# A change to a kernel

A Trainium2 kernel in Tile. Each change is traced through the code before it is run; then its result is given, and at the end why.

## The inputs

From the reference program:

~~~python
D_MODEL = 1024
BATCH = 1
SEQ = 256
DEPTH = 2
GRID_W = 64
CTX_LEN = 256
EPS = 1e-6
N_MOD = 6
ATTN_HEADS = 8
ATTN_KV_HEADS = 2
HEAD_DIM = 64
AXIS_DIM = HEAD_DIM // 2
ROPE_THETA = 10000.0
Q_BLOCK = 128
SSM_HEADS = 8
SSM_HEAD_DIM = 64
SSM_D_INNER = SSM_HEADS * SSM_HEAD_DIM
SSM_GROUPS = 2
SSM_STATE = 64
SSM_CONV_W = 3
SSM_CHUNK = 128
SSM_CONV_DIM = SSM_D_INNER + 2 * SSM_GROUPS * SSM_STATE
Q_DIM = ATTN_HEADS * HEAD_DIM
KV_DIM = ATTN_KV_HEADS * HEAD_DIM
IDX_K = Q_DIM
IDX_V = IDX_K + KV_DIM
IDX_Z = IDX_V + KV_DIM
IDX_XBC = IDX_Z + SSM_D_INNER
IDX_DT = IDX_XBC + SSM_CONV_DIM
IN_PROJ_DIM = IDX_DT + 2 * SSM_HEADS
MIX_OUT_DIM = Q_DIM + SSM_D_INNER
SC_CONV_W = 3
FFN_HIDDEN = -(-(8 * D_MODEL) // (3 * 256)) * 256
N_EVEN = (DEPTH + 1) // 2
N_ODD = DEPTH // 2
DEPTH_2 = 1
HG_HEADS = 4
HG_HEAD_DIM = 128
HG_WIDTH = HG_HEADS * HG_HEAD_DIM
DN_HEADS = 4
DN_HEAD_DIM = 128
DN_WIDTH = DN_HEADS * DN_HEAD_DIM
MIX_WIDTH = HG_WIDTH + DN_WIDTH
HG_CHUNK = 32
def setup_inputs(seed=0):
    out = dict(first_inputs(seed))
    for name, value in second_inputs(seed + 1).items():
        if name != "x":
            out[name + "_2"] = value
    return out
def setup_inputs(seed=0):
    import zlib
    import numpy as np
    out = dict(_drawn_inputs(seed))
    spreads = {}
    factors = {'ctx': 2.712,
     'hy_q_norm': 8.0,
     'hy_k_norm': 8.0,
     'hy_conv_b': 5.29,
     'hy_d_skip': 5.712,
     'hy_ssm_norm': 3.952,
     'ctx_2': 4.111,
     'c_ctx_2': 6.227,
     'norm1_w_2': 8.0,
     'norm2_w_2': 5.552,
     'hg_norm_w_2': 8.0,
     'dn_norm_w_2': 8.0,
     'b_group_2': 8.0,
     'b_expert_2': 53.019,
     'final_norm_w_2': 7.98}
    for name, (base, spread) in spreads.items():
        noise = np.random.default_rng([zlib.crc32(name.encode()), seed]).standard_normal(out[name].shape)
        drawn = base * np.exp(spread * noise) if base else spread * noise
        out[name] = jnp.asarray(drawn.astype(out[name].dtype))
    for name, factor in factors.items():
        out[name] = (out[name] * factor).astype(out[name].dtype)
    return out
~~~

## The kernel

This version passes the check below. Parts that the changes do not touch are left out, as marked.

~~~python
# ... lines 1 to 4 stand in the diff
from concourse import mybir
from concourse._compat import with_exitstack
F32 = mybir.dt.float32
F32R = mybir.dt.float32r
U32 = mybir.dt.uint32
I32 = mybir.dt.int32
AF = mybir.ActivationFunctionType
ALU = mybir.AluOpType
AX = mybir.AxisListType
PSUM = bass.MemoryType.PSUM
DRAM = bass.MemoryType.DRAM
P = 128
D = 1024
KT = D // P
# ... lines 19 to 29 left out
_CST = [
    ("ident", 128), ("us", 128), ("ones", 128), ("sel", 128), ("iota", 64), ("pow2", 16),
# ... lines 32 to 45 left out
_SHAPES = {
    "x": (256, D), "ctx": (256, D), "ctx_2": (256, D), "ada_w": (2, D, 6 * D),
    "ffn_w_gate": (2, D, 2816), "ffn_w_up": (2, D, 2816), "ffn_w_down": (2, 2816, D),
    "hy_w_in": (D, 2064), "hy_w_out": (D, D), "sc_w_in": (D, 3 * D), "sc_w_out": (D, D),
    "w_mod_2": (D, 6 * D), "w_in_2": (D, 4624), "w_out_2": (D, D),
    "w_gate_2": (16, D, 512), "w_up_2": (16, D, 512), "w_down_2": (16, 512, D),
}
def _constants():
# ... lines 54 to 59 left out
    put("ident", s == t)
# ... lines 61 to 66 left out
    row, col = np.floor(tok / 64), tok % 64
# ... lines 68 to 82 left out
    put("iota", np.broadcast_to(t[:, :64] + 1, (P, 64)))
    put("pow2", np.broadcast_to(2.0 ** np.arange(16)[None, :], (P, 16)))
    return c
def _pack(inputs):
# ... lines 87 to 108 left out
    out["cols"] = np.ascontiguousarray(np.concatenate([cols[n] for n, _ in _COLS], axis=1))
    rows = {
# ... lines 111 to 115 left out
    out["rows"] = np.ascontiguousarray(np.concatenate([rows[n].reshape(1, -1) for n, _ in _ROWS], axis=1))
    out["bias"] = np.ascontiguousarray(
        np.concatenate([a["ada_b"], a["b_mod_2"]], axis=0).reshape(3, 3, 4, 512))
    out["cst"] = _constants()
    return out
@with_exitstack
def tile_model(ctx: ExitStack, tc: tile.TileContext, aps: dict, out: bass.AP, dbg=None):
    nc = tc.nc
    stop = (dbg or {}).get("stop")
    cp = ctx.enter_context(tc.tile_pool(name="cp", bufs=1))
# ... lines 126 to 132 stand in the diff
    rows_sb = stp.tile([P, _RW], F32, name="rows_sb")
    cst = (cp.tile([P, _SA], F32, name="cst"), stp.tile([P, _SW - _SA], F32, name="cst2"))
    nc.sync.dma_start(cols_sb, aps["cols"])
    nc.sync.dma_start(cst[0], aps["cst"][:, :_SA])
    nc.sync.dma_start(cst[1], aps["cst"][:, _SA:])
    nc.gpsimd.dma_start(rows_sb, aps["rows"].to_broadcast([P, _RW]))
    def col(n):
        o, w = _COFF[n]
        return cols_sb[:, o:o + w]
# ... lines 142 to 144 left out
    def cs(n):
        o, w = _SOFF[n]
        return cst[0][:, o:o + w] if o < _SA else cst[1][:, o - _SA:o - _SA + w]
    ident, ones = cs("ident"), cs("ones")
    tagsel = ["A"]
    psum = {}
    pst = ctx.enter_context(ExitStack())
# ... lines 152 to 155 left out
    banks(A=5, F=2, G=1)
    def bank(name="b", tag=None):
        t = tag or tagsel[0]
        return psum["pool"].tile([P, 512], F32, tag=t, name=name, bufs=psum["tags"][t])
    side = []
    rate = [1]
    def pool(name):
        return tc.tile_pool(name=name, bufs=1, side="right" if tagsel[0] == "F" else "left")
    def pump(n=1):
        for _ in range(n):
# ... lines 166 to 168 left out
            for _ in range(len(side)):
                g = side.pop(0)
                try:
                    r = next(g)
                    side.append(g)
                    if r != "idle":
                        break
                except StopIteration:
                    break
            tagsel[0] = "A"
    def drain():
# ... lines 180 to 186 stand in the diff
        mm(o, l[1], r[0], False, stop)
    def f32(a):
        return a.bitcast(F32)
    cidx = [0]
    def evict(o, i):
        cidx[0] += 1
        if cidx[0] % 2:
            nc.scalar.copy(o, i)
        else:
            nc.vector.tensor_copy(o, i)
    def split_to(hi, lo, src):
        nc.scalar.copy(hi, src)
        nc.vector.tensor_sub(lo, src, f32(hi))
    def raw_tile(src, a, n):
        raw = ring.tile([P, 2048], F32, tag="raw", name="raw", bufs=NRAW)
# ... lines 202 to 204 left out
    def wsplit(raw, a, n):
        r = 1024 // n
        out = []
        for k0 in range(0, a, r):
            m = min(r, a - k0)
            hl = ring.tile([P, 2, 1024], F32R, tag="whl", name="whl", bufs=NHL)
            hi, lo = [hl[:, i, :m * n].rearrange("p (a n) -> p a n", a=m) for i in range(2)]
# ... lines 212 to 218 left out
    def wsrc(w, k0, nk, c0, n):
        return w[k0 * P:(k0 + nk) * P, c0:c0 + n].rearrange("(a p) n -> p a n", p=P)
    negh = cp.tile([P, 64], F32, name="negh")
    nc.gpsimd.memset(negh, -0.5)
    def rsq(o, i, scale, eps, shape=None):
        nc.gpsimd.tensor_scalar(o, i, scale, eps, op0=ALU.mult, op1=ALU.add)
        n = 1
        for s in o.shape[1:]:
            n *= s
        e = negh[:o.shape[0], :n]
        if len(o.shape) == 3:
            e = e.rearrange("p (a b) -> p a b", a=o.shape[1])
        nc.gpsimd.tensor_tensor(o, o, e, op=ALU.pow)
    S = [stp.tile([P, 2, 4, P], F32, name=n) for n in ("Shg", "Sdn")]
    gvs = ctx.enter_context(ExitStack())
    gvp = gvs.enter_context(tc.tile_pool(name="gv", bufs=1, side="right"))
    csil = {}
    for s, (a, b) in (("1", ("c1", "c1c")), ("2", ("c2", "c2c"))):
        t = gvp.tile([P, KT, 32], F32, name="csil" + s)
        nc.gpsimd.memset(t, 0.0)
        nc.scalar.activation(t[:, :, 0], col(a), AF.Silu)
        nc.scalar.activation(t[:, :, 1], col(b), AF.Silu)
# ... lines 241 to 248 left out
    def gemv(m, s):
        w, cn = MATS[m]
        o = bank("gv", "G")
        bs = gvp.tile([4, 512], F32, tag="gvb", name="gvb", bufs=1)
        nc.gpsimd.dma_start(bs, aps["bias"][m, s])
        for kt in range(KT):
            raw = ring.tile([P, 2048], F32, tag="raw", name="raw", bufs=NRAW)
# ... lines 256 to 259 left out
        for g in range(4):
            mm(o[32 * g:32 * g + 32, :], cs("sel")[:4, g * 32:(g + 1) * 32], bs, False, True)
        r = gvp.tile([P, 512], F32, tag="gvr", name="gvr", bufs=1)
        nc.scalar.copy(r, o)
        return r
    def gv_cols(r, nr, name):
        t = bank()
        for j in range(4):
            nc.tensor.transpose(t[:, j * P:(j + 1) * P], r[:, j * P:(j + 1) * P], ident)
        v = t.rearrange("p (j g r) -> p r g j", j=4, g=4)
        outs = []
        for i in range(nr):
            c = cp.tile([P, 4, 4], F32, name=f"{name}_{i}")
            nc.vector.tensor_copy(c, v[:, i])
            outs.append(c.rearrange("p g j -> p (g j)"))
# ... lines 275 to 279 left out
    def bc_row(d, gp):
        b = gp.tile([P, D], F32, name="gbc")
        nc.gpsimd.dma_start(b, d.rearrange("a b -> (a b)").unsqueeze(0).to_broadcast([P, D]))
# ... lines 283 to 288 left out
    def mods(m, parts):
        for i in parts:
            r = yield from gemv(m, i)
# ... lines 292 to 299 left out
    def acol(sc, nw, name):
        a = cp.tile([P, 8], F32, name=name)
        nc.vector.scalar_tensor_tensor(a, sc, 1.0, nw, op0=ALU.add, op1=ALU.mult)
        return a
    def rstd_of(x, np_):
        jk = np_.tile([P, D], F32, tag="junk", name="junk", bufs=1)
# ... lines 306 to 308 left out
        rsq(rs, ss, 1.0 / D, EPS)
# ... lines 310 to 315 left out
    def rstd_x():
        rs = sp.tile([P, 2], F32, tag="rs2", name="rs2", bufs=2)
        nc.gpsimd.tensor_add(rs, SSQ[:, :, 0], SSQ[:, :, 1])
        rsq(rs, rs, 1.0 / D, EPS)
        return rs
    def norm_steps(a, sh, hi, lo, src=None, xsplit=None):
        with pool("nrm") as np_:
            if src is None:
                xs, rs = X, rstd_x()
            else:
                xs = []
                rs = sp.tile([P, 2], F32, tag="rs2", name="rs2", bufs=2)
                for b in range(2):
                    x = np_.tile([P, D], F32, tag="xn", name="xn", bufs=2)
                    nc.gpsimd.dma_start(x, src[b * P:(b + 1) * P, :])
                    jk = np_.tile([P, D], F32, tag="junk", name="junk", bufs=1)
                    square_sum(rs[:, b:b + 1], x, jk)
                    xs.append(x)
                rsq(rs, rs, 1.0 / D, EPS)
            dg = []
            for b in range(2):
                dg.append(np_.tile([P, P], F32, name=f"dg{b}"))
                nc.vector.tensor_scalar(dg[b], ident, rs[:, b:b + 1], None, op0=ALU.mult)
            for k in range(KT):
# ... lines 340 to 343 left out
                nc.scalar.activation(h, t[:, :256], AF.Identity, scale=a[:, k:k + 1], bias=sh[:, k:k + 1])
# ... lines 345 to 349 left out
            if xsplit is not None:
                for b in range(2):
                    n = np_.tile([P, D], F32, tag="xn", name="xn", bufs=2)
                    nc.scalar.activation(n, xs[b], AF.Copy, scale=rs[:, b:b + 1])
                    nc.vector.tensor_copy(xsplit[b][0], n)
                    nc.vector.tensor_sub(xsplit[b][1], n, f32(xsplit[b][0]))
    X = [cp.tile([P, D], F32, name=f"x{b}") for b in range(2)]
    for b in range(2):
        nc.gpsimd.dma_start(X[b], aps["x"][b * P:(b + 1) * P, :])
    def residual(b, n, o, g, tp):
        t = tp.tile([P, 512], F32, tag="rt", name="rt", bufs=2)
        nc.vector.tensor_mul(t, o, g[:, n * 512:(n + 1) * 512])
        x = X[b][:, n * 512:(n + 1) * 512]
        nc.vector.tensor_add(x, x, t)
        square_sum(SSQ[:, b, n:n + 1], x, t)
    def out_proj(w, lh, ll, gd, first=None, after=None):
        with tc.tile_pool(name="op", bufs=1) as op:
            g = bc_row(gd, op)
            for n in range(2):
                o = [bank() for _ in range(2)]
                for k0 in (0, 4):
                    wt = first(n) if first is not None and k0 == 0 else wtile(wsrc(w, k0, 4, n * 512, 512), 4, 512)
# ... lines 372 to 377 left out
                    if n and not k0 and after is not None:
# ... lines 379 to 381 left out
            if after is not None:
                after(1, op)
    def dump(name, ap):
        if dbg is not None and name in dbg:
            nc.gpsimd.dma_start(dbg[name], ap)
    def hybrid(begin):
        w = aps["hy_w_in"]
        with ExitStack() as stack:
# ... lines 390 to 394 left out
            with tc.tile_pool(name="nrm0", bufs=1) as np_:
                xT = np_.tile([P, KT, 512], F32, name="xT")
                for s in range(2):
                    xn = []
                    for b in range(2):
                        n = np_.tile([P, D], F32, tag="xn", name="xn", bufs=4)
# ... lines 401 to 428 left out
                t = hs.tile([P, 512], F32, tag="rp", name="cv", bufs=3)
# ... lines 430 to 472 left out
                t = hs.tile([P, 512], F32, tag="rp", name="rp", bufs=3)
# ... lines 474 to 492 left out
                sq = hs.tile([P, 512], F32, tag="rp", name="sq", bufs=3)[:, :P].rearrange("p (h d) -> p h d", h=2)
# ... lines 494 to 524 left out
                sq = hs.tile([P, 8, 64], F32, tag="rp", name="sq", bufs=3)
# ... lines 526 to 555 left out
            at = stack.enter_context(tc.tile_pool(name="at", bufs=1))
# ... lines 557 to 623 left out
    def ssd(hp, xbc, dtT, gy):
# ... lines 625 to 686 left out
        S = {}
# ... lines 688 to 699 left out
        for j in range(4):
            G = {}
            for dr in range(2):
# ... lines 703 to 717 left out
                last = (127, 128)[dr]
# ... lines 719 to 748 left out
        nc.scalar.activation(t, t, AF.Exp, scale=-1.0)
        nc.scalar.activation(t, t, AF.Ln, bias=1.0)
        nc.vector.scalar_tensor_tensor(o, x, 0.0, t, op0=ALU.max, op1=ALU.add)
    def ffn(i, a, sh):
        wg, wu, wd = aps["ffn_w_gate"][i], aps["ffn_w_up"][i], aps["ffn_w_down"][i]
        with tc.tile_pool(name=f"ff{i}", bufs=1) as fp:
# ... lines 755 to 757 left out
            with tc.tile_pool(name=f"fg{i}", bufs=1) as gp:
                ac = [gp.tile([P, D], F32, name=f"ac{b}") for b in range(2)]
                g2 = bc_row(need(f"g2_{i}"), gp)
                chunks = [(c * 512, 512) for c in range(5)] + [(2560, 256)]
                prev = None
                def down(c0, n, th, tl, last):
                    for nh in range(2):
                        o = [bank("do") for _ in range(2)]
                        wt = wtile(wsrc(wd, c0 // P, n // P, nh * 512, 512), n // P, 512)
                        for k in range(n // P):
                            for b in range(2):
                                mm3(o[b], (th[:, k, b * P:(b + 1) * P], tl[:, k, b * P:(b + 1) * P]),
                                    wt[k], k == 0, k == n // P - 1)
                        for b in range(2):
                            v = ac[b][:, nh * 512:(nh + 1) * 512]
                            x = X[b][:, nh * 512:(nh + 1) * 512]
                            if last:
                                residual(b, nh, o[b], g2, gp)
                            elif c0 == 0:
                                nc.scalar.copy(v, o[b])
                            else:
                                nc.vector.tensor_add(v, v, o[b])
                                if c0 == chunks[-2][0]:
                                    nc.vector.tensor_mul(v, v, g2[:, nh * 512:(nh + 1) * 512])
                                    nc.vector.tensor_add(x, x, v)
                for ci, (c0, n) in enumerate(chunks):
                    sl = []
# ... lines 785 to 796 left out
                                t = gp.tile([P, 512], F32, tag=f"sl{b}", name="sl", bufs=1)
# ... lines 798 to 811 left out
                    prev = (c0, n, th, tl)
                down(*prev, True)
    def shortconv(a, sh, g1):
        w = aps["sc_w_in"]
        cw = col("scw").rearrange("p (f j) -> p f j", f=8)
        with tc.tile_pool(name="sc", bufs=1) as sc:
# ... lines 818 to 822 left out
            for fg in range(4):
# ... lines 824 to 845 left out
                yf = y.rearrange("p f t -> p (f t)")
# ... lines 847 to 849 left out
    def final(i):
        with tc.tile_pool(name=f"fn{i}", bufs=1) as fp:
# ... lines 852 to 884 left out
        nc.scalar.activation(lf, lf, AF.Exp, scale=-1.0)
        nc.scalar.activation(lf, lf, AF.Ln, bias=1.0)
        nc.vector.scalar_tensor_tensor(kf, f, 0.0, lf, op0=ALU.max, op1=ALU.add)
        nc.vector.scalar_tensor_tensor(lf, f, 0.0, lf, op0=ALU.min, op1=ALU.subtract)
        nc.scalar.activation(kf, kf, AF.Exp, scale=-1.0)
# ... lines 890 to 962 left out
    def hg_core(A, U, q, v, g, S, mh, ml, res):
        with tc.tile_pool(name="hgl", bufs=1) as hp:
# ... lines 965 to 983 left out
            for lv in range(8):
# ... lines 985 to 1004 left out
                sh = list(abe.shape)
# ... lines 1006 to 1044 left out
    def dn_conv(i, hi, lo, lat, res, dp, hp, bufs):
# ... lines 1046 to 1048 left out
        for o in po:
            raw.append(hp.tile([P, 2, 256], F32, tag="scr", name="raw", bufs=bufs))
            evict(raw[-1], o)
        def taps():
            r = dp.tile([P, 4, 256], F32, tag="q" if i == 0 else "big", name=f"qkv{i}", bufs=1 if i == 0 else 2)
            for j, o in enumerate(raw):
                for f in range(2):
# ... lines 1056 to 1059 left out
                    yv = y.rearrange("p (r c) -> p r c", r=n)
                    ov = o[:, f, :].rearrange("p (r c) -> p r c", r=n)
                    ncl = 256 // n
                    for a in range(3):
                        for b in range(3):
# ... lines 1065 to 1068 left out
                            c0, c1 = max(0, -dc), ncl - max(0, dc)
# ... lines 1070 to 1092 left out
    def dn_core(res, S, lat, dp, both):
# ... lines 1094 to 1096 left out
        with pool("dn") as hp:
# ... lines 1098 to 1176 left out
            def join(cs_, lv):
                m = 1 << lv
                gs = [(c, dr) for c in cs_ for dr in range(2)]
# ... lines 1180 to 1221 left out
            yield from wait("k")
# ... lines 1223 to 1250 left out
            if lat:
                yield from wait("q")
# ... lines 1253 to 1265 left out
            yield from wait("v")
# ... lines 1267 to 1273 left out
            for c in range(2):
                yield from weights(c)
            O = {}
            for step in range(2):
                for dr in range(2):
                    c = step if dr == 0 else 1 - step
                    tk = slice(c * P, (c + 1) * P)
                    zero = not lat and step == 0
                    n = slice(dr * 4, dr * 4 + 4)
# ... lines 1283 to 1287 left out
                    for h in range(4):
                        e = slice(h * P, (h + 1) * P)
                        mm(vp[:, e], Y[c, dr][:, h, :], V[c][:, h, :], True, zero)
                        if not zero:
                            mm(vp[:, e], WT[c][:, 4 * dr + h, :], S[:, dr, h, :], False, True)
# ... lines 1293 to 1295 left out
                    if lat:
                        qs = bank("qs")
                        for h in range(4):
                            mm(qs[:, h * P:(h + 1) * P], res["q"][:, h, tk], S[:, dr, h, :])
# ... lines 1300 to 1302 left out
                        else:
                            for h in range(4):
                                nc.vector.scalar_tensor_tensor(O[c][:, h, :], qs[:, h * P:(h + 1) * P],
                                                               dec[:, 0, c, dr * 4 + h:dr * 4 + h + 1], O[c][:, h, :],
                                                               op0=ALU.mult, op1=ALU.add)
# ... lines 1308 to 1317 left out
                    if zero:
                        nc.scalar.copy(S[:, dr].rearrange("p h e -> p (h e)"), su)
                    else:
                        for h in range(4):
                            n = dr * 4 + h
                            nc.vector.scalar_tensor_tensor(S[:, dr, h, :], S[:, dr, h, :], dec[:, 2, c, n:n + 1],
                                                           su[:, h * P:(h + 1) * P], op0=ALU.mult, op1=ALU.add)
                    yield
            if lat:
                yield from wait("done")
                for c in range(2):
                    head_norm(O[c], res["zg"][c], rq[:, 4 * c:4 * c + 4], sc("hnq"), *res["done"], 4, c)
                    yield
    def mixer2_ctx(Shg, Sdn, a, sh):
        with pool("m2c") as dp:
            res = {}
            with pool("m2ch") as hp:
                hi = hp.tile([P, KT, 256], F32R, name="c_hi")
                lo = hp.tile([P, KT, 256], F32R, name="c_lo")
                yield from norm_steps(a, sh, hi, lo, src=aps["ctx_2"])
                yield from hg_ctx(hi, lo, Shg)
                with pool("m2cs") as sp_:
                    dn_gates(hi, lo, res, dp, sp_)
                    for i in (1, 2):
                        t = yield from dn_conv(i, hi, lo, False, res, dp, sp_, 2)
                        yield from t
            yield from dn_core(res, Sdn, False, dp, False)
    def mixer2(Shg, Sdn, a, sh):
        w = aps["w_in_2"]
        with tc.tile_pool(name="m2", bufs=1) as mp, ExitStack() as right:
            dp = right.enter_context(tc.tile_pool(name="m2d", bufs=1, side="right"))
            zg = [dp.tile([P, 4, P], F32, name=f"zg{b}") for b in range(2)]
            hi = mp.tile([P, KT, 256], F32R, name="l_hi")
            lo = mp.tile([P, KT, 256], F32R, name="l_lo")
            norm_mod(a, sh, hi, lo)
            res = {}
            with tc.tile_pool(name="hgr", bufs=1) as rp:
                hv = rp
                NS = 2
                raw = hg_tiles(rp)
# ... lines 1358 to 1366 left out
                side.append(gates)
# ... lines 1368 to 1370 left out
                side.append(hg_core(*raw, Shg, hi, lo, res))
                qt = run(dn_conv(0, hi, lo, True, res, dp, hv, NS))
                side.append(qt)
# ... lines 1374 to 1376 left out
                side.append(vt)
                run(hg_rest(hi, lo, raw, 1))
                po = run(proj_tok(w, 4096, hi, lo))
                for b, o in enumerate(po):
                    nc.scalar.activation(flat(zg[b]), o, AF.Silu)
                    nc.gpsimd.tensor_mul(zg[b], zg[b], row("dnn").unsqueeze(1).to_broadcast([P, 4, P]))
                res["zg"] = zg
                res["done"] = hi, lo
# ... lines 1385 to 1389 left out
            if stop != "mx2":
                wload.extend(wloader(moes.enter_context(tc.tile_pool(name="mw", bufs=1, side="right"))))
                wload[1](NMW)
            out_proj(aps["w_out_2"], hi, lo, MOD["g1_2"], after=after)
    def router(a, sh):
# ... lines 1395 to 1398 left out
        for k in range(KT):
            mm(o[:, :20], sh[:, k:k + 1].to_broadcast([P, P]), rw[:, k, :], k == 0, k == KT - 1)
# ... lines 1401 to 1403 left out
        rsx = cp.tile([P, 2], F32, name="rsx")
        acc = []
        def after(n, op):
            if n == 0:
                acc.extend([bank("lg", "H") for _ in range(2)])
            for b in range(2):
                t = bank("xT", "F")
                for j in range(4):
                    nc.tensor.transpose(t[:, j * P:(j + 1) * P], X[b][:, (4 * n + j) * P:(4 * n + j + 1) * P], ident)
                xT = op.tile([P, 4, P], F32, tag="xT", name="xT", bufs=2)
                (nc.vector.tensor_copy if b == 1 else nc.scalar.copy)(xT.rearrange("p k t -> p (k t)"), t)
                for j in range(4):
                    mm(acc[b][:, :20], xT[:, j, :], wa[:, 4 * n + j, :], n == 0 and j == 0, n == 1 and j == 3)
            if n == 1:
                nc.gpsimd.tensor_add(rsx, SSQ[:, :, 0], SSQ[:, :, 1])
                rsq(rsx, rsx, 1.0 / D, EPS)
                for b in range(2):
                    nc.vector.scalar_tensor_tensor(lg[:, b, :], acc[b][:, :20], rsx[:, b:b + 1], cb,
                                                   op0=ALU.mult, op1=ALU.add)
        return after, lg, rsx
    def route(lg, rp):
        def small(n, name):
            return rp.tile([P, 2, n], F32, name=name)
        def g4(t):
            return t.rearrange("p b (g j) -> p b g j", g=4)
        iota4 = cs("iota")[:, :4].unsqueeze(1)
        def first_max(v, n, name):
            m, i = rp.tile([P, n], F32, name=name + "m"), rp.tile([P, n], F32, name=name + "i")
            oh, c = rp.tile([P, n, 4], F32, name=name + "o"), rp.tile([P, n, 4], F32, name=name + "c")
            def b4(t):
                return t.unsqueeze(2).to_broadcast([P, n, 4])
            nc.vector.tensor_reduce(m, v, axis=AX.X, op=ALU.max)
            nc.vector.tensor_tensor(oh, v, b4(m), op=ALU.is_equal)
            nc.vector.scalar_tensor_tensor(c, oh, -1024.0, iota4.to_broadcast([P, n, 4]), op0=ALU.mult, op1=ALU.add)
            nc.vector.tensor_reduce(i, c, axis=AX.X, op=ALU.min)
            nc.vector.tensor_tensor(oh, c, b4(i), op=ALU.is_equal)
            return m, oh
# ... lines 1441 to 1444 left out
        e5 = rp.tile([P, 8, 4], F32, name="e5")
        nc.vector.scalar_tensor_tensor(e5, O1, -1e30, e, op0=ALU.mult, op1=ALU.add)
        m2, O2 = first_max(e5, 8, "b")
        gm, G = first_max(lg[:, :, 0:4], 2, "g")
        Gb = G.rearrange("p b g -> p (b g)").unsqueeze(2).to_broadcast([P, 8, 4])
        O12 = rp.tile([P, 8, 4], F32, name="O12")
# ... lines 1451 to 1453 left out
        def later(gate):
            ex, gw = small(4, "gex"), rp.tile([P, 2], F32, name="gw")
            nc.vector.tensor_sub(ex, lg[:, :, 0:4], gm.unsqueeze(2).to_broadcast([P, 2, 4]))
            nc.scalar.activation(ex, ex, AF.Exp)
            nc.vector.tensor_reduce(gw, ex, axis=AX.X, op=ALU.add)
            nc.vector.reciprocal(gw, gw)
            d, w1 = rp.tile([P, 8], F32, name="d"), rp.tile([P, 8], F32, name="w1")
            nc.vector.tensor_sub(d, m2, m1)
            nc.scalar.activation(d, d, AF.Exp)
            nc.vector.tensor_scalar(w1, d, 1.0, None, op0=ALU.add)
            nc.vector.reciprocal(w1, w1)
            nc.vector.tensor_mul(w1.rearrange("p (b g) -> p b g", b=2), w1.rearrange("p (b g) -> p b g", b=2),
                                 gw.unsqueeze(2).to_broadcast([P, 2, 4]))
            nc.vector.tensor_mul(d, d, w1)
            gv = gate.rearrange("p b (g j) -> p (b g) j", g=4)
            nc.vector.tensor_mul(O1, O1, w1.unsqueeze(2).to_broadcast([P, 8, 4]))
            nc.vector.tensor_mul(O2, O2, d.unsqueeze(2).to_broadcast([P, 8, 4]))
            nc.vector.tensor_add(O1, O1, O2)
            nc.vector.tensor_mul(gv, O1, Gb)
# ... lines 1473 to 1508 stand in the diff
                mm(o[:, 0:16], cs("us"), sel[:, 0, :])
                mm(o[:, 16:32], cs("us"), sel[:, 1, :], True, False)
                mm(o[:, 16:32], ones, sel[:, 0, :], False, True)
# ... lines 1512 to 1531 stand in the diff
            return v.rearrange("a b -> (a b)").unsqueeze(0).to_broadcast([P, D]).unsqueeze(1)
        for e in range(16):
            srcs += [[wsrc(aps[w][e], k0, 2, 0, 512) for w in ("w_gate_2", "w_up_2")] for k0 in (0, 2, 4, 6)]
            srcs += [aps["w_down_2"][e][r * 256:(r + 1) * 256, :].rearrange("(a p) n -> p a n", p=P) for r in range(2)]
        srcs.append([wide(aps["fn"][1:2, :])])
        queue = []
        cnt = [0]
        def ahead(n):
            while len(queue) < n and cnt[0] < len(srcs):
                i = cnt[0] % (NMW + NRAW + NHL)
                if i < NMW:
                    t = wp.tile([P, 2048], F32, tag="mw", name="mw", bufs=NMW)
                elif i < NMW + NHL:
                    t = ring.tile([P, 2048], F32, tag="whl", name="mwl", bufs=NHL)
                else:
                    t = ring.tile([P, 2048], F32, tag="raw", name="mwr", bufs=NRAW)
                src = srcs[cnt[0]]
                if isinstance(src, list):
                    v = t.rearrange("p (i a n) -> p i a n", i=2, n=src[0].shape[-1])
                    for i in range(len(src)):
                        nc.sync.dma_start(v[:, i], src[i])
                else:
                    v = t.rearrange("p (a n) -> p a n", a=src.shape[1])
                    nc.sync.dma_start(v, src)
                queue.append(v)
                cnt[0] += 1
        def take(n):
            ahead(n)
            out = queue[:n]
# ... lines 1561 to 1574 stand in the diff
                    nc.tensor.transpose(t[:, b * P:(b + 1) * P], oh[:, b].rearrange("p e s -> p (e s)"), ident)
                for b in range(2):
                    for r in range(2):
                        mm(t[rows(r), 256 + b * P:256 + (b + 1) * P], oh[:, b, 1 - r, :], ident)
# ... lines 1579 to 1647 stand in the diff
                        for u in range(2):
# ... lines 1649 to 1655 stand in the diff
                ahead(NAHEAD)
                w = take(6)
                if prev is not None:
                    if h == 1:
# ... lines 1660 to 1687 stand in the diff
            for b in range(2):
                for n in range(2):
                    jk = mp.tile([P, 512], F32, tag="yf", name="jk", bufs=1)
                    square_sum(SSQ[:, b, n:n + 1], out_[b][n], jk)
            rs = rstd_x()
            for b in range(2):
                for n in range(2):
                    c = slice(n * 512, (n + 1) * 512)
                    nc.vector.scalar_tensor_tensor(X[b][:, c], out_[b][n], rs[:, b:b + 1], w[:, c],
                                                   op0=ALU.mult, op1=ALU.mult)
                    nc.sync.dma_start(out[b * P:(b + 1) * P, c], X[b][:, c])
    def stopped(s):
# ... lines 1700 to 1702 left out
        for b in range(2):
            nc.sync.dma_start(out[b * P:(b + 1) * P, :], X[b])
        return True
    def gemvs():
        yield from mods(0, (1, 2))
        if stop != "hy":
            yield from mods(2, (0,))
            yield from mods(1, (0, 1, 2))
            yield from mods(2, (1, 2))
    def context(S):
# ... lines 1713 to 1715 left out
        yield from mixer2_ctx(*S, acol(c[:, 8:16], col("n12"), "a2c"), c[:, 0:8])
    def begin():
        side.append(gemvs())
        if stop not in ("hy", "ffn0", "sc", "ffn1", "fn1"):
            side.append(context(S))
# ... lines 1721 to 1741 left out
    moes = ctx.enter_context(ExitStack())
# ... lines 1743 to 1746 left out
    mixer2(*S, acol(c[:, 8:16], col("n12"), "a2l"), c[:, 0:8])
    if stopped("mx2"):
        return
    banks(A=4, U=1, D=1, F=1, G=1)
    moe(a2m, MOD["sh2_2"], *rout)
def _build(nc, packed, dbg=None):
    args = {n: nc.dram_tensor(f"in_{n}_dram", a.shape, F32, kind="ExternalInput").ap() for n, a in packed.items()}
    o = nc.dram_tensor("out_0_dram", (256, D), F32, kind="ExternalOutput").ap()
    with tile.TileContext(nc, schedule_with_timeline_sim=True) as tc:
        tile_model(tc, args, o, dbg)
def kernel(**inputs):
    import concourse.bacc as _bacc
    from concourse.bass_utils import run_bass_kernel_spmd as _run
# ... lines 1760 to 1763 left out
    return r.results[0]["out_0_dram"].reshape(1, 256, D)
~~~

## The check

Each version is built for the chip and then run in the instruction-level simulator with its race detector on. The run must end, and the outputs must be finite and agree with the reference within bounds. A version can fail by a data race, a semaphore race, a deadlock, NaN or inf, wrong values, a read of memory that it has not written, or a refusal by the build. The simulator fills memory that was never written with NaN and refuses most reads of bytes that still belong to an earlier tile. Tile gives a tile its slot at its first write; tiles of one tag take their slots in the order in which the code first writes them, while other ready work may be reordered; a deadlock over slots is found when the kernel is built.

## Change 1, to the kernel above

~~~diff
--- before.py
+++ after.py
@@ -1,4 +1,4 @@
-from contextlib import ExitStack
+from contextlib import ExitStack, nullcontext
 import numpy as np
 import concourse.bass as bass
 import concourse.tile as tile
@@ -126,7 +126,8 @@
     ring = ctx.enter_context(tc.tile_pool(name="ring", bufs=1))
     sp = ctx.enter_context(tc.tile_pool(name="sp", bufs=2))
     dram = ctx.enter_context(tc.tile_pool(name="dram", bufs=1, space=DRAM))
-    NRAW, NHL, NMW, NAHEAD = 3, 3, 13, 19
+    NRAW, NHL, NMW, NAHEAD = 3, 3, 14, 20
+    MORE = ((64, 32), (96, 64), (160, 64), (224, 32))
     states = ctx.enter_context(ExitStack())
     stp = states.enter_context(tc.tile_pool(name="states", bufs=1, side="right"))
     cols_sb = stp.tile([P, _CW], F32, name="cols_sb")
@@ -180,7 +181,7 @@
         while side:
             pump()
     def mm(o, l, r, start=True, stop=True):
-        nc.tensor.matmul(o, l, r, start=start, stop=stop)
+        return nc.tensor.matmul(o, l, r, start=start, stop=stop)
     def mm3(o, l, r, start, stop):
         mm(o, l[0], r[0], start, False)
         mm(o, l[0], r[1], False, False)
@@ -1473,36 +1474,46 @@
         return sel, later
     def moe(a, sh, lg, rsx):
         with tc.tile_pool(name="moe", bufs=1) as mp:
-            xn = [mp.tile([P, D], F32, name=f"xn{b}") for b in range(2)]
-            for b in range(2):
-                nc.scalar.activation(xn[b], X[b], AF.Copy, scale=rsx[:, b:b + 1])
             pos = mp.tile([P, 2, 16], F32, name="pos")
             gate = mp.tile([P, 2, 16], F32, name="gates")
-            over = mp.tile([P, 3], I32, name="over")
+            over = mp.tile([P, len(MORE)], I32, name="over")
             def onehot(q):
                 oh = mp.tile([P, 2, 2, 64], F32, tag="oh", name="oh", bufs=2)
+                ohr = mp.tile([P, 2, 2, 64], F32, tag="ohr", name="ohr", bufs=2)
+                for b in range(2):
+                    for h in range(2):
+                        nc.vector.tensor_scalar(ohr[:, b, h, :], cs("iota"), pos[:, b, 2 * q + h:2 * q + h + 1],
+                                                rsx[:, b:b + 1], op0=ALU.is_equal, op1=ALU.mult)
                 for b in range(2):
                     nc.vector.tensor_tensor(oh[:, b], cs("iota").unsqueeze(1).to_broadcast([P, 2, 64]),
                                             pos[:, b, 2 * q:2 * q + 2].unsqueeze(2).to_broadcast([P, 2, 64]),
                                             op=ALU.is_equal)
-                return oh
-            def gather(oh, xg, k4):
+                return oh, ohr.rearrange("p b e s -> p b (e s)")
+            def gather(ohr, xg, ks):
+                n = ohr.shape[2]
                 t = bank("ga", "G")
-                for j in range(4):
-                    k = 4 * k4 + j
-                    for b in range(2):
-                        mm(t[:, j * P:(j + 1) * P], xn[b][:, k * P:(k + 1) * P],
-                           oh[:, b].rearrange("p e s -> p (e s)"), b == 0, b == 1)
-                for j in range(4):
-                    k = 4 * k4 + j
-                    affine(xg[:, k, :], t[:, j * P:(j + 1) * P], k)
-            def affine(o, i, k):
-                if k % 2:
-                    nc.scalar.activation(o, i, AF.Identity, scale=a[:, k:k + 1], bias=sh[:, k:k + 1])
-                else:
-                    nc.vector.tensor_scalar(o, i, a[:, k:k + 1], sh[:, k:k + 1], op0=ALU.mult, op1=ALU.add)
+                def products(js):
+                    for j in js:
+                        for b in range(2):
+                            mm(t[:, j * n:(j + 1) * n], X[b][:, ks[j] * P:(ks[j] + 1) * P], ohr[:, b, :], b == 0,
+                               b == 1)
+                def rest():
+                    products(range(len(ks) - 2, len(ks)))
+                    for j, k in enumerate(ks):
+                        o, i = xg[:, k, :], t[:, j * n:(j + 1) * n]
+                        if k % 2:
+                            nc.scalar.activation(o, i, AF.Identity, scale=a[:, k:k + 1], bias=sh[:, k:k + 1])
+                        else:
+                            nc.vector.tensor_scalar(o, i, a[:, k:k + 1], sh[:, k:k + 1], op0=ALU.mult, op1=ALU.add)
+                products(range(len(ks) - 2))
+                return rest
             def newx():
                 return mp.tile([P, KT, P], F32, tag="xg", name="xg", bufs=2)
+            out_ = [[bank("cmb") for _ in range(2)] for _ in range(2)]
+            def start(b):
+                for n in range(2):
+                    mm(out_[b][n], ident, X[b][:, n * 512:(n + 1) * 512], True, False)
+            start(0)
             with tc.tile_pool(name="rt", bufs=1) as rp:
                 sel, later = route(lg, rp)
                 o = bank("pos", "D")
@@ -1512,20 +1523,20 @@
                 nc.vector.scalar_tensor_tensor(pos, o[:, :32].rearrange("p (b e) -> p b e", b=2), 1.0, sel,
                                                op0=ALU.add, op1=ALU.mult)
                 oh, xg = onehot(0), newx()
-                for k4 in range(2):
-                    gather(oh, xg, k4)
+                for k in range(0, KT, 4):
+                    gather(oh[1], xg, range(k, k + 4))()
                 t = bank("tot", "F")
                 mm(t[:, 0:16], ones, sel[:, 0, :], True, False)
                 mm(t[:, 0:16], ones, sel[:, 1, :], False, True)
                 later(gate)
-                ov = rp.tile([P, 3, 16], F32, name="ov")
-                for i in range(3):
-                    nc.vector.scalar_tensor_tensor(ov[:, i, :], t[:, 0:16], 64.0 * (i + 1), cs("pow2"),
+                ov = rp.tile([P, len(MORE), 16], F32, name="ov")
+                for i, (p, _) in enumerate(MORE):
+                    nc.vector.scalar_tensor_tensor(ov[:, i, :], t[:, 0:16], float(p), cs("pow2"),
                                                    op0=ALU.is_gt, op1=ALU.mult)
-                of = rp.tile([P, 3], F32, name="of")
+                of = rp.tile([P, len(MORE)], F32, name="of")
                 nc.vector.tensor_reduce(of, ov, axis=AX.X, op=ALU.add)
                 nc.vector.tensor_copy(over, of)
-            experts(xn, pos, gate, over, oh, xg, onehot, newx, gather, affine)
+            experts(out_, start, rsx, pos, gate, over, oh, xg, onehot, newx, gather)
     def wloader(wp):
         srcs = []
         def wide(v):
@@ -1561,14 +1572,15 @@
             del queue[:n]
             return out
         return take, ahead
-    def experts(xn, pos, gate, over, oh, xg, onehot, newx, gather, affine):
+    def experts(out_, start, rsx, pos, gate, over, oh, xg, onehot, newx, gather):
         take, ahead = wload
         with tc.tile_pool(name="ex", bufs=1) as mp:
-            words = [nc.values_load(over[0:1, i:i + 1], min_val=0, max_val=65535) for i in range(3)]
             iota = cs("iota")
             g2 = bc_row(MOD["g2_2"], mp)
-            def rows(g):
-                return slice(64 * g, 64 * g + 64)
+            def word(i):
+                return nc.values_load(over[0:1, i:i + 1], min_val=0, max_val=65535)
+            def rows(g, S=64):
+                return slice(S * g, S * g + S)
             def places(oh):
                 t = bank("ohT", "F")
                 for b in range(2):
@@ -1579,69 +1591,84 @@
                 ohT = mp.tile([P, 2, 256], F32R, tag="ohT", name="ohT", bufs=1)
                 nc.scalar.copy(ohT.rearrange("p n t -> p (n t)"), t)
                 return ohT
-            def hidden(x, w):
+            def hidden(x, w, S=64):
                 o = bank("gu", "U")
+                c = 4 * S
                 for k in range(KT):
-                    for h in range(2):
-                        last = nc.tensor.matmul(o[rows(h), :], x[:, k, :], w[k // 2][:, :, k % 2, h * 256:(h + 1) * 256],
-                                                start=k == 0, stop=k == KT - 1)
+                    for g in range(P // S):
+                        last = mm(o[rows(g, S), :2 * c], x[:, k, :], w[k // 2][:, :, k % 2, g * c:(g + 1) * c],
+                                  k == 0, k == KT - 1)
                 sl = mp.tile([P, 256], F32, tag="slx", name="sl", bufs=1)
-                nc.scalar.activation(sl, o[:, :256], AF.Silu)
-                nc.vector.tensor_mul(sl, sl, o[:, 256:])
+                nc.scalar.activation(sl[:, :c], o[:, :c], AF.Silu)
+                nc.vector.tensor_mul(sl[:, :c], sl[:, :c], o[:, c:2 * c])
                 return sl, last
-            def down(sl, w, h, oh, e, tag):
+            def down(sl, w, h, oh, e, tag, S=64, fill=None):
+                G, c = P // S, 8 * S
                 t = bank("aT", "F")
-                for r in range(2):
+                for g in range(G):
                     for b in range(2):
-                        mm(t[rows(r), 256:257], oh[:, b, :], gate[:, b, e:e + 1], b == 0, b == 1)
+                        mm(t[rows(g, S), 256:257], oh[:, b, :], gate[:, b, e:e + 1], b == 0, b == 1)
                 gs = mp.tile([P, 1], F32, tag="gs" + tag, name="gs", bufs=2)
                 nc.vector.tensor_copy(gs, t[:, 256:257])
-                for j in range(2):
-                    nc.tensor.transpose(t[:, j * P:(j + 1) * P], sl[:, j * P:(j + 1) * P], ident)
+                for j in range(S // 32):
+                    last = nc.tensor.transpose(t[:, j * P:(j + 1) * P], sl[:, j * P:(j + 1) * P], ident)
+                if fill is not None:
+                    with tc.issue_after(last.ins):
+                        fill()
                 aT = mp.tile([P, 256], F32, tag="aT", name="aT", bufs=1)
-                nc.scalar.copy(aT, t[:, :256])
+                nc.scalar.copy(aT[:, :4 * S], t[:, :4 * S])
                 o = bank("dn", tag)
                 for k in range(4):
-                    c0 = (k % 2) * P + (k // 2) * 64
-                    for r in range(2):
-                        n = r ^ h
-                        mm(o[rows(r), :], aT[:, c0:c0 + 64], w[4 + k // 2][:, k % 2, n * 512:(n + 1) * 512],
-                           k == 0, k == 3)
+                    g0, j = divmod(k, S // 32)
+                    for g in range(G):
+                        n = G - 1 - g if h else g
+                        mm(o[rows(g, S), :c], aT[:, j * P + g0 * S:j * P + (g0 + 1) * S],
+                           w[4 + k // 2][:, k % 2, n * c:(n + 1) * c], k == 0, k == 3)
                 return o, gs
-            def gated(y, o, gs, h):
+            def gated(y, o, gs, h, S=64):
+                G, c = P // S, 8 * S
                 yf = mp.tile([P, 512], F32, tag="yf", name="yf", bufs=1)
-                for r in range(2):
-                    v, n = rows(r), r ^ h
-                    yh, yl = [t[n][v, :] for t in y]
-                    nc.vector.scalar_tensor_tensor(yf[v, :], o[v, :], gs[v, :], g2[v, n * 512:(n + 1) * 512],
+                if S < 64:
+                    nc.gpsimd.memset(yf, 0.0)
+                for g in range(G):
+                    v, n = rows(g, S), G - 1 - g if h else g
+                    yv = yf[v, n * c % 512:n * c % 512 + c]
+                    nc.vector.scalar_tensor_tensor(yv, o[v, :c], gs[v, :], g2[v, n * c:(n + 1) * c],
                                                    op0=ALU.mult, op1=ALU.mult)
-                    nc.scalar.copy(yh, yf[v, :])
-                    nc.vector.tensor_sub(yl, yf[v, :], f32(yh))
-            def more(e, w, p):
-                o1 = mp.tile([P, 2, 64], F32, tag="o1", name="o1", bufs=1)
+                    if y is not None:
+                        yh, yl = [t[n][v, :] for t in y]
+                        nc.scalar.copy(yh, yv)
+                        done[0] = nc.vector.tensor_sub(yl, yv, f32(yh))
+                return yf
+            def more(e, w, p, S):
+                G = P // S
+                o1, or_ = [mp.tile([P, 2, S], F32, tag=f"o1{u}", name="o1", bufs=1) for u in "ab"]
                 for b in range(2):
-                    nc.vector.tensor_scalar(o1[:, b, :], iota, 64.0 * p, pos[:, b, e:e + 1], op0=ALU.add,
+                    nc.vector.tensor_scalar(o1[:, b, :], iota[:, :S], float(p), pos[:, b, e:e + 1], op0=ALU.add,
                                             op1=ALU.is_equal)
-                x = mp.tile([P, KT, 64], F32, tag="yf", name="x1", bufs=1)
-                t = bank("g1", "G")
-                for k in range(KT):
-                    for b in range(2):
-                        mm(t[:, k * 64:(k + 1) * 64], xn[b][:, k * P:(k + 1) * P], o1[:, b, :], b == 0, b == 1)
-                for k in range(KT):
-                    affine(x[:, k, :], t[:, k * 64:(k + 1) * 64], k)
-                o, gs = down(hidden(x, w)[0], w, 0, o1, e, "G")
+                    nc.vector.tensor_scalar(or_[:, b, :], o1[:, b, :], rsx[:, b:b + 1], None, op0=ALU.mult)
+                x = mp.tile([P, KT, S], F32, tag="yf", name="x1", bufs=1)
+                gather(or_, x, range(KT))()
+                o, gs = down(hidden(x, w, S)[0], w, 0, o1, e, "G", S)
                 t = bank("ohT", "F")
                 for b in range(2):
-                    for r in range(2):
-                        mm(t[rows(r), b * P:(b + 1) * P], o1[:, b, :], ident)
-                ohT = mp.tile([P, 256], F32R, tag="ohTm", name="ohT", bufs=1)
+                    for g in range(G):
+                        mm(t[rows(g, S), b * P:(b + 1) * P], o1[:, b, :], ident)
+                ohT = mp.tile([P, 256], F32, tag="ohTm", name="ohT", bufs=1)
                 nc.scalar.copy(ohT, t[:, :256])
-                y = [mp.tile([P, 512], F32R, tag="ym" + u, name="y", bufs=1) for u in "hl"]
-                gated([(t, t) for t in y], o, gs, 0)
+                y = gated(None, o, gs, 0, S)
                 for b in range(2):
-                    for u in range(2):
-                        for n in range(2):
-                            mm(out_[b][n], ohT[rows(n), b * P:(b + 1) * P], y[u][rows(n), :], False, False)
+                    for n in range(2):
+                        mm(out_[b][n], ohT[rows(n), b * P:(b + 1) * P], y[rows(n), :], False, False)
+            def others(e, w, i=0):
+                p, S = MORE[i]
+                if i:
+                    words.append(word(i))
+                with tc.If((words[i] & (1 << e)) > 0):
+                    more(e, w, p, S)
+                    if i + 1 < len(MORE):
+                        others(e, w, i + 1)
+                        words.pop()
             def combine(ohT, ys, last):
                 for b in range(2):
                     for n in range(2):
@@ -1649,7 +1676,7 @@
                             mm(out_[b][n], ohT[:, n, b * P:(b + 1) * P], ys[u][n], False, last and u == 1)
             def outputs():
                 return [[mp.tile([P, 512], F32R, tag=f"y{u}{n}", name="y", bufs=1) for n in range(2)] for u in "hl"]
-            out_ = [[bank("cmb") for _ in range(2)] for _ in range(2)]
+            words, done = [word(0)], [None]
             prev = None
             for e in range(16):
                 q, h = e // 2, e % 2
@@ -1660,28 +1687,26 @@
                         ys = outputs()
                     gated(ys, *prev, 1 - h)
                 if h == 0 and q < 7:
-                    oh2, nxt = onehot(q + 1), newx()
+                    with tc.issue_after(done[0].ins) if e else nullcontext():
+                        oh2, nxt = onehot(q + 1), newx()
                 sl, last = hidden(xg[:, :, rows(h)], w)
-                prev = down(sl, w, h, oh[:, :, h, :], e, "D")
+                fill = None
                 with tc.issue_after(last.ins):
                     if e == 0:
-                        for b in range(2):
-                            for n in range(2):
-                                mm(out_[b][n], ident, X[b][:, n * 512:(n + 1) * 512], True, False)
+                        start(1)
                     if h == 0 and q > 0:
                         combine(ohT, ys, False)
+                    if h == 1:
+                        ohT = places(oh[0])
                     if q < 7:
                         for k4 in ((), (0, 1))[h] if q == 0 else (h,):
-                            gather(oh2, nxt, k4)
-                    if h == 1:
-                        ohT = places(oh)
-                        oh, xg = oh2, nxt
-                with tc.If((words[0] & (1 << e)) > 0):
-                    more(e, w, 1)
-                    with tc.If((words[1] & (1 << e)) > 0):
-                        more(e, w, 2)
-                        with tc.If((words[2] & (1 << e)) > 0):
-                            more(e, w, 3)
+                            if fill is not None:
+                                fill()
+                            fill = gather(oh2[1], nxt, range(4 * k4, 4 * k4 + 4))
+                prev = down(sl, w, h, oh[0][:, :, h, :], e, "D", fill=fill)
+                if h == 1:
+                    oh, xg = oh2, nxt
+                others(e, w)
             gated(ys, *prev, 1)
             combine(ohT, ys, True)
             w = take(1)[0][:, 0, 0, :]
~~~

### Trace

1. Hunks in order.
   - Imports add `nullcontext`.
   - `NRAW, NHL, NMW, NAHEAD = 3, 3, 14, 20` adds one "mw" slot; `MORE` is new.
   - `mm` returns its instruction.
   - `moe`: `xn` goes and `ohr` (tag "ohr", 2 slots) comes; `over` and `ov` widen to 4. `gather` splits into products and `rest`, on bank G. `out_` (tag A) is made in `moe`, and `start(0)` runs before `route`.
   - `experts`: words are loaded lazily. `hidden`, `down`, `gated` and `more` take a slot width S. `fill` runs inside `down`, `places` comes before `down`, and `others` recurses through the Ifs.

2. Weight queue. The slots are 14 "mw" + 3 "raw" + 3 "whl" = 20, equal to `NAHEAD` and to the modulus `NMW + NRAW + NHL`. At e=0, `ahead(20)` fills the queue and `take(6)` leaves 14. At e=1 six more loads reuse the slots of expert 0's six tiles, whose readers, `more` included, were all written earlier. There are 16·6+1 = 97 sources, so e=15 takes tiles 91 to 96 and the last `take(1)` gets the norm row. No load waits on a later reader.

3. Space. The extra "mw" slot costs 8 KiB per partition; `xn` gave 2·4 KiB. "ohr" adds 2·1 KiB, the old "ymh"/"yml" free 2·2 KiB, and a second o1 tile adds 0.5 KiB. The expert phase shrinks by about 1.5 KiB. While `out_proj` runs with the pool already open there is 8 KiB more and no `xn` to give back. The pools live there are partly left out, so that total cannot be formed.

4. Does folding the scale into the one-hot keep the values? `ohr` is `(iota == pos) * rsx[:, b:b+1]`, so X·ohr sums X·rstd over the chosen token, as `xn`·oh did. Both pointer scalars are fp32, which the Trainium skill requires to match. `rsx` lives in `cp`, and X is next written only in the final loop.

5. Gather. In the main path n=128, and 4·128 = 512 columns is one bank. `products(range(2))` runs at once; `rest` does j=2,3 and then the affines. In `more`, 8·64 = 512 or 8·32 = 256 columns are used, with six products and then two. Each group's pair b=0, b=1 finishes before the next start, so no open group shares the bank. The G bank stays open between the halves: does anything else take G meanwhile? For q≥1, `fill` runs in the same expert's `down`, before `others`. At e=1, `fill()` for k4=0 precedes the second gather, whose own rest runs in `down`. At e=0 `fill` is None. G is free when `more` takes it.

6. Bank F (one slot). At h=1, `places` takes it and `nc.scalar.copy(ohT..., t)` empties it; then `down` takes "aT". Only `combine` at the next h=0 reads `ohT`, and the combine of q-1 was written before `places(q)`. `fill` is tied by `tc.issue_after(last.ins)` to a transpose written earlier and needs only G, the xg slot and ohr. No wait points forward, so no slot cycle forms.

7. Accumulators. The four `out_` tiles fill A=4, and 4+1+1+1+1 = 8 banks. `start(0)` and, at e=0, `start(1)` open each bank with start=True. The first `more` comes after `start(1)`, and the first `combine` at e=2. Nothing else printed takes tag A here; the left-out lines of `route` are not visible. Every bank is started before it is added to.

8. S=32 through `hidden`: G=4, c=128. Group g writes `o[32g:32g+32, :256]` from gate and up columns 128g onward. The output starts at partitions 0, 32, 64 and 96, which are legal column tiles; `gemv` already writes them. Each group owns its quadrant, and the Trainium skill scopes the bit clearing of a first matmul to bank × written quadrants, so the four open groups do not disturb each other.

9. `down` at S=32: one transpose puts hidden unit 128·g0+p at row p, columns 32·g0 onward. `divmod(k, 1)` gives g0=k, j=0, and `w[4 + k // 2][:, k % 2]` is hidden rows 128k onward. At S=64, `divmod(k, 2)` gives column j·128+g0·64, the old c0. For h=1, `G - 1 - g` equals `r ^ h` at G=2.

10. Could `gated` at S=32 leave unwritten bytes in yf? `nc.gpsimd.memset(yf, 0.0)` covers the whole tile. Group 0 fills rows 0-31, columns 0-255, and group 1 rows 32-63, columns 256-511; groups 2 and 3 do the same for output half 1. `ohT` repeats the one-hot in each 32-row group, so the K=64 product over `rows(n)` picks the right half and adds zeros elsewhere. At S=64 all 512 columns are written. The NaN question closes on that memset.

11. Tag "yf" has one slot. `x1` ([P,8,S], at most 2 KiB) is last read by `hidden`, and `gated` writes yf later. The next nested `x1` waits for the `out_` products. `ohT` and y are both F32, so operand types agree. The K=64 halves go to different banks (n=0 and n=1), so the two row tiles never share one.

12. Coverage: 64+32=96, 96+64=160, 160+64=224, 224+32=256. The thresholds count>64, 96, 160 and 224 nest. `iota` runs 1..64, and `iota[:, :S] + p` meets the 1-based `pos`.

13. Words. `words=[word(0)]`. In `others(e, w, 1)` the append gives length 2, so `words[1]` exists; levels 2 and 3 extend to 4, and the three pops return it to 1. Each load sits inside the branch that uses it, and `over` is written before `experts`. At most four values are live. Whether the builder accepts a load inside an If is not shown, nor does the Trainium skill say; this remains the residual risk.

14. `done[0]`: at e=0 the null context is taken. At e=2, `gated(ys, *prev, 1)` has just set it, in the same block after expert 1's If. `more` passes y=None and leaves it alone. `last` from `nc.tensor.transpose` needs `.ins`, the attribute already used on a matmul's return.

15. Loop end: at e=15 `places(oh[0])` and `down` use oh before `oh, xg = oh2, nxt` rebinds stale names, which nothing reads afterwards. The argument orders of `experts` agree at call and definition.

16. No printed line leads to a failure. The riskiest new access is the partly filled yf read whole by the K=64 products, closed by the memset. Remaining doubt is over space during `out_proj` and register loads under an If. The forecast is a pass.

Verdict before the run: it passes the check (chance of passing: 81 in 100).

### Result

The version passed the check.

## Why change 1 passed

A near version failed with a data race:

~~~text
PsumBankConflict: PSUM bank conflict (core 0): PE WRITE(cmb_9989) and the earlier PE WRITE(cmb_9989) both use PSUM bank 0, partitions 0-31, and nothing orders them: the earlier instruction is PE instruction #5847 and engine PE is only synchronized with PE instructions through #5846. PSUM collision: two Tensor Engine matmuls from different row tiles (stationary operands at SBUF partitions 0 and 32, tiling mode 32x128) write the same PSUM bank quadrant (partitions 0-127 and 0-127) without ordering. The PE array runs different row tiles of one tiling mode concurrently; on trn2 this is NRT error 1004 (PSUM_COLLISION) at 4 or more fp32 columns per matmul and silently wrong sums at 1-2 columns.
[cut]
~~~

From that version to this one (the hunks that bear on the fault; 11 others are left out):

~~~diff
--- before.py
+++ after.py
@@ -1621,18 +1629,18 @@
                 G, c = P // S, 8 * S
                 yf = mp.tile([P, 512], F32, tag="yf", name="yf", bufs=1)
+                if S < 64:
+                    nc.gpsimd.memset(yf, 0.0)
                 for g in range(G):
                     v, n = rows(g, S), G - 1 - g if h else g
-                    yh, yl = [t[n][v, :] for t in y]
-                    nc.vector.scalar_tensor_tensor(yf[v, :c], o[v, :c], gs[v, :], g2[v, n * c:(n + 1) * c],
+                    yv = yf[v, n * c % 512:n * c % 512 + c]
+                    nc.vector.scalar_tensor_tensor(yv, o[v, :c], gs[v, :], g2[v, n * c:(n + 1) * c],
                                                    op0=ALU.mult, op1=ALU.mult)
-                    if S == 64:
-                        nc.scalar.copy(yh, yf[v, :c])
-                        nc.vector.tensor_sub(yl, yf[v, :c], f32(yh))
-                if S < 64:
-                    yh, yl = [t[0] for t in y]
-                    nc.scalar.copy(yh, yf[:, :c])
-                    nc.vector.tensor_sub(yl, yf[:, :c], f32(yh))
+                    if y is not None:
+                        yh, yl = [t[n][v, :] for t in y]
+                        nc.scalar.copy(yh, yv)
+                        done[0] = nc.vector.tensor_sub(yl, yv, f32(yh))
+                return yf
             def more(e, w, p, S):
-                G, c = P // S, 8 * S
+                G = P // S
                 o1, or_ = [mp.tile([P, 2, S], F32, tag=f"o1{u}", name="o1", bufs=1) for u in "ab"]
                 for b in range(2):
@@ -1647,14 +1655,10 @@
                     for g in range(G):
                         mm(t[rows(g, S), b * P:(b + 1) * P], o1[:, b, :], ident)
-                ohT = mp.tile([P, 256], F32R, tag="ohTm", name="ohT", bufs=1)
+                ohT = mp.tile([P, 256], F32, tag="ohTm", name="ohT", bufs=1)
                 nc.scalar.copy(ohT, t[:, :256])
-                y = [mp.tile([P, c], F32R, tag="ym" + u, name="y", bufs=1) for u in "hl"]
-                gated([[t] * G for t in y], o, gs, 0, S)
+                y = gated(None, o, gs, 0, S)
                 for b in range(2):
-                    for u in range(2):
-                        for g in range(G):
-                            n, r = divmod(g * c, 512)
-                            mm(out_[b][n][:, r:r + c], ohT[rows(g, S), b * P:(b + 1) * P], y[u][rows(g, S), :],
-                               False, False)
+                    for n in range(2):
+                        mm(out_[b][n], ohT[rows(n), b * P:(b + 1) * P], y[rows(n), :], False, False)
             def others(e, w, i=0):
                 p, S = MORE[i]
~~~

The place most likely to break is the product in `more` that adds the overflow rows into the four `out_` banks. With `S=32`, G=4 and c=256.

The near version looped `for g in range(G)` with `n, r = divmod(g * c, 512)`. Its stationary `ohT[rows(g, S), ...]` starts at partition 0 for g=0 and 32 for g=1, yet both give n=0: one bank, columns 0-255 and 256-511. The message reports exactly such a pair: two matmuls into `cmb`, stationary operands at partitions 0 and 32, "tiling mode 32x128", bank 0, with nothing ordering PE instruction #5847. Which `out_` tile bank 0 holds is not printed; likely `out_[0][0]`.

The deciding rule is in the message and on the Trainium skill's PSUM page: different row tiles of one tiling mode may not write one bank and quadrant at once. Disjoint columns do not help.

This version issues `mm(out_[b][n], ohT[rows(n), ...], y[rows(n), :], False, False)`. Row tile 0-63 goes only to n=0 and row tile 64-127 only to n=1, so no bank gets two row tiles from these products. Each K=64 product now spans two 32-row groups, so `yv = yf[v, n * c % 512:...]` places each group's columns and `nc.gpsimd.memset(yf, 0.0)` makes the rest add zero.

On a chip. No chip run of this version is shown, and a pass in the simulator leaves that open.

The trace in hindsight. The forecast was right. Step 11 decided it: the K=64 halves go to different banks, "so the two row tiles never share one". Step 10 supplied the zero fill that makes those products correct.

Step 6 is false in "Only `combine` at the next h=0 reads `ohT`": for q=7 the reader is `combine(ohT, ys, True)` after the loop. Its conclusion stands. Step 13's "Each load sits inside the branch that uses it" holds for words 1 to 3 only: `word(0)` is loaded before the expert loop, outside any If. Its count of live values stands.

The pass settles step 13's doubt about a register load inside an If, and step 3's about space with 14 "mw" slots, as far as the build goes. Step 3's total during `out_proj` and step 7's tag A use in `route` rested on left-out lines.

To carry over. When a change cuts a matmul's contraction into partition groups, list for each group the stationary start partition and the destination bank: two row tiles of one tiling mode must not write the same bank and quadrant unordered, even at disjoint columns.
